# A change to a kernel

A Trainium2 kernel in raw Bass. Each change is traced through the code before it is run; then its result is given, and at the end why.

## The inputs

From the reference program:

~~~python
D_MODEL = 1024
BATCH = 1
SEQ = 256
DEPTH = 2
GRID_W = 64
N_MIXERS = 3
N_A = len(range(0, DEPTH, N_MIXERS))
N_B = len(range(1, DEPTH, N_MIXERS))
N_C = len(range(2, DEPTH, N_MIXERS))
NA_HEADS = 16
NA_HEAD_DIM = D_MODEL // NA_HEADS
NA_KH = 8
NA_KW = 16
MLA_HEADS = 16
MLA_NOPE = 64
MLA_ROPE = 32
MLA_V = D_MODEL // MLA_HEADS
MLA_Q_RANK = 256
MLA_KV_RANK = 256
ROPE_THETA = 10000.0
Q_BLOCK = 128
HG_EXPAND = 128
HG_HEADS = D_MODEL // HG_EXPAND
HG_F = HG_EXPAND
HG_V = D_MODEL // HG_HEADS
HG_CHUNK = 64
PEER_HEADS = 8
PEER_NKEYS = 128
PEER_EXPERTS = PEER_NKEYS * PEER_NKEYS
PEER_DK = 256
PEER_TOPK = 16
PEER_TOK_BLOCK = 128
NORM_EPS = 1e-5
DN_ALPHA = (2.0 * DEPTH) ** 0.25
DN_BETA = (8.0 * DEPTH) ** -0.25
kernel_name = 'hybrid_natten_mla_hgrn2_peer_encoder'
F32 = jnp.float32
_drawn_inputs = setup_inputs
def setup_inputs(seed: int = 0) -> dict:
    key = jax.random.key(seed)
    ks = jax.random.split(key, 24)
    nrm = lambda k, shape, scale: jax.random.normal(k, shape, F32) * scale
    D = D_MODEL
    return {
        'x': nrm(ks[0], (BATCH, SEQ, D), 1.0),
        'na_w_in': nrm(ks[1], (N_A, D, 3 * D), D ** -0.5),
        'na_rel_bias': nrm(ks[2], (N_A, NA_HEADS, 2 * NA_KH - 1, 2 * NA_KW - 1), 0.1),
        'na_w_out': nrm(ks[3], (N_A, D, D), DN_BETA * D ** -0.5),
        'mla_w_in': nrm(ks[4], (N_B, D, MLA_Q_RANK + MLA_KV_RANK + MLA_ROPE), D ** -0.5),
        'mla_q_norm': 1.0 + nrm(ks[5], (N_B, MLA_Q_RANK), 0.01),
        'mla_kv_norm': 1.0 + nrm(ks[6], (N_B, MLA_KV_RANK), 0.01),
        'mla_w_q_up': nrm(ks[7], (N_B, MLA_Q_RANK, MLA_HEADS * (MLA_NOPE + MLA_ROPE)), MLA_Q_RANK ** -0.5),
        'mla_w_kv_up': nrm(ks[8], (N_B, MLA_KV_RANK, MLA_HEADS * (MLA_NOPE + MLA_V)), MLA_KV_RANK ** -0.5),
        'mla_w_out': nrm(ks[9], (N_B, MLA_HEADS * MLA_V, D), DN_BETA * (MLA_HEADS * MLA_V) ** -0.5),
        'hg_w_in': nrm(ks[10], (N_C, D, 5 * D), D ** -0.5),
        'hg_lower_bound': nrm(ks[11], (DEPTH, 2, D), 0.1),
        'hg_norm': 1.0 + nrm(ks[12], (N_C, D), 0.01),
        'hg_w_out': nrm(ks[13], (N_C, D, D), DN_BETA * D ** -0.5),
        'peer_w_q': nrm(ks[14], (DEPTH, D, PEER_HEADS * PEER_DK), D ** -0.5),
        'peer_sub_keys': nrm(ks[15], (DEPTH, 2, PEER_NKEYS, PEER_DK // 2), (PEER_DK // 2) ** -0.5),
        'peer_u': nrm(ks[16], (DEPTH, PEER_EXPERTS, D), D ** -0.5),
        'peer_v': nrm(ks[17], (DEPTH, PEER_EXPERTS, D), DN_BETA * PEER_HEADS ** -0.5),
        'ln_mix_g': 1.0 + nrm(ks[18], (DEPTH, D), 0.01),
        'ln_mix_b': nrm(ks[19], (DEPTH, D), 0.01),
        'ln_ffn_g': 1.0 + nrm(ks[20], (DEPTH, D), 0.01),
        'ln_ffn_b': nrm(ks[21], (DEPTH, D), 0.01),
    }
def setup_inputs(seed=0):
    import zlib
    import numpy as np
    out = dict(_drawn_inputs(seed))
    spreads = {}
    factors = {'na_rel_bias': 5.534,
     'mla_q_norm': 8.0,
     'mla_kv_norm': 8.0,
     'ln_mix_g': 3.257,
     'ln_mix_b': 3.187,
     'ln_ffn_g': 3.67,
     'ln_ffn_b': 3.413}
    for name, (base, spread) in spreads.items():
        noise = np.random.default_rng([zlib.crc32(name.encode()), seed]).standard_normal(out[name].shape)
        drawn = base * np.exp(spread * noise) if base else spread * noise
        out[name] = __import__('jax').numpy.asarray(drawn.astype(out[name].dtype))
    for name, factor in factors.items():
        out[name] = (out[name] * factor).astype(out[name].dtype)
    return out
~~~

## The kernel

This version passes the check below. Parts that the changes do not touch are left out, as marked.

~~~python
import concourse.bass as bass
from concourse import mybir
from contextlib import ExitStack
P = 128
D = 1024
TOK = 256
TILES = TOK // P
DK = D // P
LAYERS = 2
ALPHA = (2.0 * LAYERS) ** 0.25
EPS = 1e-5
GRID_W = 64
# ... lines 13 to 15 left out
PAIRS = HEADS // 2
HD = 64
PAIR = 2 * HD
NA_SCALE = HD ** -0.5
RANK = 256
RK = RANK // P
ROPE = 32
QW = HD + ROPE
KVW = 2 * HD
# ... lines 25 to 34 left out
RING = 8
# ... lines 36 to 45 left out
TOP = 8
# ... lines 47 to 51 left out
SPAN = 160
REST = TOK - SPAN
BY_STORE = [0, 4, 1, 5, 2, 6, 3, 7]
SEEN = [(0, SPAN), (REST, TOK)]
def program(nc, xT, na_w, na_bias, na_w_out, mla_latkv, mla_latq, mla_qn, mla_qr, mla_qs, mla_kn, mla_vu,
# ... lines 57 to 63 left out
    with ExitStack() as ctx:
        def sb(name, shape, dt=f32):
            return ctx.enter_context(nc.sbuf_tensor(name, shape, dt))
        def sem(name):
            return ctx.enter_context(nc.semaphore(name))
# ... lines 69 to 73 left out
        cols = sb("cols", [P, 2 * 3 * DK + 2 * RK])
        g_col = cols[:, 0:3 * DK].rearrange("p (n k) -> p n k", n=3)
        b_col = cols[:, 3 * DK:6 * DK].rearrange("p (n k) -> p n k", n=3)
        norm_col = cols[:, 6 * DK:]
        cos_sin = sb("cos_sin", [P, 2 * TOK])
        cos_t, sin_t = cos_sin[:, 0:TOK], cos_sin[:, TOK:]
        rope_k = sb("rope_k", [P, TILES, 2, ROPE])
        xh = sb("xh", [P, D])
        hT = sb("hT", [P, DK, TOK])
        ln_stats = sb("ln_stats", [P, 2, 6])
        ln_mv = sb("ln_mv", [P, 2])
        ln_std = sb("ln_std", [P, 1])
        ln_rstd = sb("ln_rstd", [P, 1])
        uv = sb("uv", [P, RING, 2, D])
        line = uv[:, :, :, :].rearrange("p s h d -> p (s h) d")
        out_rows = sb("out_rows", [P, D])
        diag = sb("diag", [P, DIAGS, P])
        bias_room = sb("bias", [P, D])
        bias = bias_room[:, 0:BIAS_RING * 2 * SPAN].rearrange("p (b i n) -> p b i n", b=BIAS_RING, i=2)
        Kt = sb("Kt", [P, PAIRS, TOK])
        V = sb("V", [P, TILES, D])
        QQ = sb("QQ", [P, TILES, PAIRS, P])
# ... lines 96 to 101 stand in the diff
        cT_kv = sb("cT_kv", [P, RK, P])
        cT_q = sb("cT_q", [P, RK, P])
        rope_a = sb("rope_a", [P, 2, P])
        rope_b = sb("rope_b", [P, 2, P])
        c_ss = sb("c_ss", [P, 2])
        c_std = sb("c_std", [P, 2])
        c_rstd = sb("c_rstd", [P, 1])
        probs = [sb(f"probs{i}", [P, 2, TOK]) for i in range(2)]
        probsT = [sb(f"probsT{i}", [P, 2, TILES, P]) for i in range(2)]
        oT_pair = sb("oT", [P, 2, P])
        oT = [oT_pair[:, i, :] for i in range(2)]
        own_nmax = sb("own_nmax", [P, HEADS])
        own_sum = sb("own_sum", [P, HEADS])
        new_nmax = sb("new_nmax", [P, HEADS])
        new_sum = sb("new_sum", [P, HEADS])
        joint_nmax = new_nmax
        own_shift = sb("own_shift", [P, HEADS])
        own_scale = own_shift
        joint_sum = sb("joint_sum", [P, HEADS])
        joint_rsum = joint_sum
        squares = probs[0][:, 0, :]
# ... lines 123 to 127 left out
        w_latkv = sb("w_latkv", [P, DK, LATKV])
        w_latq = sb("w_latq", [P, DK, RANK])
# ... lines 130 to 143 left out
        through = [kept[h][c] for h in (2, 3, 5) for c in range(2)]
# ... lines 145 to 173 left out
        vsum = sb("vsum", [P, D])
        own_out = vsum
        mixed = [rope_a[:, :, :].rearrange("p a n -> p (a n)"), rope_b[:, :, :].rearrange("p a n -> p (a n)")]
        y01 = ctx.enter_context(nc.psum_tensor("y01", [P, TILES, 2, 512], f32))
        px = ctx.enter_context(nc.psum_tensor("px", [P, 2, 512], f32))
        spare = ctx.enter_context(nc.psum_tensor("spare", [P, 2, 512], f32))
        Y = [y01[:, t, :, :] for t in range(TILES)]
        B = {2: y01[:, 1, 0, :], 3: y01[:, 1, 1, :], 4: px[:, 0, :], 5: px[:, 1, :], 6: spare[:, 0, :], 7: spare[:, 1, :]}
        s_const = sem("constants_made"); s_pool = sem("pool_step")
        s_xT = [sem(f"xT_half_loaded{i}") for i in range(2)]; s_keys = sem("keysT_loaded"); s_small = sem("small_tables_loaded")
        s_latkv = sem("latent_kv_weights_loaded"); s_latq = sem("latent_q_weights_loaded")
        s_kn = sem("k_up_weights_loaded"); s_vu = sem("v_up_weights_loaded"); s_qn = sem("q_up_weights_loaded")
        s_qrs = sem("q_rope_weights_loaded"); s_rows = sem("ln_rows_loaded")
        s_line = [sem(f"line_item_landed{i}") for i in range(LINE)]
        s_through = [sem(f"value_or_out_rows_landed{i}") for i in range(THROUGH)]
        s_k6 = sem("rest_of_keys6_projected")
        s_pair = {j: [sem(f"pair{j}_weights_landed{i}") for i in range(2)] for j in whole_pair}
        s_side = sem("side_rows_landed"); s_split = {n: sem(f"out_rows_in_two_places_landed{n}") for n in (PAIRS + 7, 3 * PAIRS + 3, 3 * PAIRS + 7)}
        s_qn_again = sem("q_up_weights_landed_again"); s_qrs_again = sem("q_rope_weights_landed_again")
        s_ahead = {n: sem(f"out_rows_ahead_landed{n}") for n in [PAIRS, PAIRS + 1, 3 * PAIRS + 1, 3 * PAIRS + 2] + [2 * l * PAIRS + PAIRS + 4 + i for l in range(LAYERS) for i in range(HELD)]}
        s_select = sem("row_selectors_made")
        s_bias = [sem(f"bias_landed{i}") for i in range(BIAS_RING)]
# ... lines 196 to 202 stand in the diff
        s_joint = sem("joint_row_max_ready"); s_new = sem("new_exps_and_scales_done"); s_mixed = sem("parts_joined")
        s_first_half = sem("first_half_of_sums_done"); s_var = sem("ln_var_ready"); s_std = sem("ln_std_ready"); s_xhat = sem("ln_xhat_ready")
        s_css = sem("latent_squares"); s_cstd = sem("latent_std"); s_cn = sem("latents_normed")
        s_hT = [sem(f"hT_chunks_stored_half{i}") for i in range(2)]
        s_px = sem("px_ready")
        s_gates = sem("gates_ready"); s_bd = sem("best_minus_max"); s_be = sem("best_exp"); s_top = sem("experts_chosen"); s_top8 = sem("first_experts_chosen"); s_best = sem("top_expert_chosen")
        s_uv = [sem(f"expert_rows_landed{i}") for i in range(RING)]
        s_dot = sem("dot_done"); s_gelu = sem("gelu_done"); s_wts = sem("weights_ready")
        s_vrow = sem("v_row_added_by_vector")
        s_diag = sem("diag_ready"); s_acc = sem("v_accumulated")
        s_last = sem("last_norm_ready"); s_out = sem("out_stored")
        block = ctx.enter_context(nc.Block())
        def norm_no(layer, ffn_norm, tile):
            return 4 * layer + 2 * ffn_norm + tile
        def pair_no(layer, tile, j):
            return (2 * layer + tile) * PAIRS + j
        def row_no(layer, g, k):
            return layer * STEPS + g * TOPK + k
        def on_vector(layer, g, k):
            if g < PH - 1:
                if layer == 0 and g == 0:
# ... lines 224 to 244 left out
        line_no["K", 6] = LINE - 1
        for j in range(PAIRS):
            line_no["O", 2 * PAIRS + j] = LINE + j
        def rest_bank(j):
            return 6 if j in whole_pair else 2 + j % 2
# ... lines 250 to 256 left out
        room_ahead = {PAIRS: xh[:, :], PAIRS + 1: QQ[:, 0, :, :].rearrange("p j n -> p (j n)"),
# ... lines 258 to 261 left out
        split_room = {PAIRS + 7: [latkv_tail, half_row[:, :]], 3 * PAIRS + 3: [latkv_tail, QQ[:, 1, QUADS:, :].rearrange("p j n -> p (j n)")],
                      3 * PAIRS + 7: [half_row[:, :], cos_sin[:, :]]}
        select = [rope_a[:, i, :] for i in range(2)]
        side_no = {("Q", 6): 0}
# ... lines 266 to 270 left out
        job = {}
# ... lines 272 to 282 left out
        def _(pe):
            T = nc.tensor
            def bank_free(b):
                if fills[b]:
                    pe.wait_ge(s_free[b], fills[b])
            def filled(b, name):
                fills[b] += 1
                job[name] = fills[b]
# ... lines 291 to 299 left out
            def item(part, j):
# ... lines 301 to 305 left out
                return w.rearrange("p (k n) -> p k n", k=DK)
# ... lines 307 to 319 left out
            def spread_ln_row(i):
# ... lines 321 to 323 left out
                bank_free(7)
                T.matmul(B[7], select[i // 2], out_rows[:, i % 2 * 512:(i % 2 + 1) * 512], start=True, stop=True)\
                 .then_inc(s_full[7], 1)
                filled(7, ("row", i))
# ... lines 328 to 332 left out
            def project(part, j, b, w, width):
                for k in range(DK):
                    if (part, j, k) == ("K", 0, DK // 2):
                        pe.wait_ge(s_xT[1], 16)
                    last = T.matmul(B[b][:, 0:width], w[:, k, :], hT[:, k, 0:width], start=(k == 0), stop=(k == DK - 1))
                last.then_inc(s_full[b], 1)
                filled(b, (part, j))
            def rest_of_keys(j):
                b = rest_bank(j)
                w = item("K", j)
                bank_free(b)
                for k in range(DK):
                    last = T.matmul(B[b][:, 0:REST], w[:, k, :], hT[:, k, SPAN:TOK], start=(k == 0), stop=(k == DK - 1))
                if j == 6:
                    last.then_inc(s_k6, 1)
            def rest_of_queries(j):
                b = rest_bank(j)
                w = item("Q", j)
                for k in range(DK):
                    last = T.matmul(B[b][:, P:2 * P], w[:, k, :], hT[:, k, P:TOK], start=(k == 0), stop=(k == DK - 1))
                last.then_inc(s_full[b], 1)
                filled(b, ("rest", j))
            def project_v(j, w, some):
                if some[0] == (0, 0):
                    bank_free(3)
                for t, k in some:
                    last = T.matmul(B[3][:, t * P:(t + 1) * P], hT[:, k, t * P:(t + 1) * P], w[:, k, :],
                                    start=(k == 0), stop=(k == DK - 1))
                if some[-1] == (TILES - 1, DK - 1):
                    last.then_inc(s_full[3], 1)
                    filled(3, ("V", j))
# ... lines 364 to 377 stand in the diff
                    last.then_inc(s_full[6], 1)
# ... lines 379 to 389 stand in the diff
                if i == 1:
                    last.then_inc(s_full[b], 1)
                    filled(b, ("S", n, i))
                else:
                    last.then_inc(s_sc0, 1)
            def own_scores(d, h, b):
                e, i = divmod(h, 2)
                if h == 0:
                    bank_free(b)
                else:
                    pe.wait_ge(s_own_head, 3 * d + h)
                at = (1 - i) * HD + e * ROPE
                dst = B[b][:, h * P:(h + 1) * P]
                T.matmul(dst, Q_blocks[i * HD:(i + 1) * HD, 2 * d + e, i, :], Kt[i * HD:(i + 1) * HD, 2 * d + e, 0:P],
                         start=True, stop=False)
                last = T.matmul(dst, Q_blocks[at:at + ROPE, 2 * d + e, i, :], kpe[at:at + ROPE, 0:P], start=False, stop=True)
                if h < 3:
                    last.then_inc(s_own_head, 1)
                else:
                    last.then_inc(s_full[b], 1)
                    filled(b, ("QS", 0, d))
            def new_scores(d, b):
                bank_free(b)
# ... lines 413 to 417 left out
                filled(b, ("QS", 1, d))
            def quad_transposes(keys, d, b, scores_in):
                pe.wait_ge(s_free[scores_in], job["QS", keys, d])
                bank_free(b)
# ... lines 422 to 425 left out
                filled(b, ("QT", keys, d))
            def quad_values(keys, d, b, transposed_in):
                pe.wait_ge(s_free[transposed_in], job["QT", keys, d])
                bank_free(b)
                p = quad(probsT[d % 2][:, :, :, :].rearrange("p i k q -> p (i k q)"))
                for h in range(4):
                    at = (4 * d + h) * HD
                    last = T.matmul(B[b][:, h * HD:(h + 1) * HD], p[:, h, :], V[:, keys, at:at + HD], start=True, stop=True)
                last.then_inc(s_full[b], 1)
                filled(b, ("QV", keys, d))
            def mixed_transposes(d, b):
                pe.wait_ge(s_mixed, d + 1)
                bank_free(b)
# ... lines 439 to 441 left out
                filled(b, ("MT", d))
            def transposes(n):
                b = t_bank[n // PAIRS]
                pe.wait_ge(s_prob, softmax_no(n) + 1)
                bank_free(b)
# ... lines 447 to 451 left out
                filled(b, ("T", n))
            def weighted_values(n):
                b, j = pv_bank[n // PAIRS], n % PAIRS
                pe.wait_ge(s_free[t_bank[n // PAIRS]], job["T", n])
                bank_free(b)
                for i in range(2):
                    for kt in range(TILES):
                        at = j * PAIR + i * HD
                        last = T.matmul(B[b][i * HD:(i + 1) * HD, 0:P], V[:, kt, at:at + HD],
                                        probsT[n % 2][:, i, kt, :], start=(kt == 0), stop=(kt == TILES - 1))
                last.then_inc(s_full[b], 1)
                filled(b, ("PV", n))
            def out_product(n, w):
# ... lines 465 to 475 left out
                last.then_inc(s_y, 1)
            def norm_transposes(n, half, b):
                pe.wait_ge(s_xhat, 2 * n + half + 1)
                bank_free(b)
# ... lines 480 to 483 left out
                filled(b, ("LN", n, half))
# ... lines 485 to 493 left out
            def load_px(layer, t):
                for b in (4, 5):
                    bank_free(b)
                for k in range(DK):
                    last = T.transpose(px[:, k // 4, (k % 4) * P:(k % 4 + 1) * P], hT[:, k, t * P:(t + 1) * P], ident[:, :])
                last.then_inc(s_px, 1)
            def queries(layer, g, c, b, fresh=None):
                t = g // PH
                pe.wait_ge(s_kept[g % PH], 32 * (layer + 1))
                w = kept[g % PH][c].rearrange("p (k n) -> p k n", k=DK)
                if c == 0:
                    bank_free(b)
# ... lines 506 to 510 left out
                if c == 1:
                    last.then_inc(s_full[b], 1)
                    filled(b, ("q", layer, g))
            def key_scores(layer, g, qb, b):
                pe.wait_ge(s_free[qb], job["q", layer, g])
                bank_free(b)
# ... lines 517 to 520 left out
                filled(b, ("ks", layer, g))
            def latents_kv(t, b, some, fresh=None):
                if some[0] == 0:
                    pe.wait_ge(s_latkv, 16)
                    bank_free(b)
                for k in some:
                    if fresh:
                        hT_chunk_ready(*fresh, k)
                    last = T.matmul(B[b][:, 0:LATKV], hT[:, k, t * P:(t + 1) * P], w_latkv[:, k, :],
                                    start=(k == 0), stop=(k == DK - 1))
                if some[-1] == DK - 1:
                    last.then_inc(s_full[b], 1)
                    filled(b, ("lat", latent_no(t, 0)))
            def latents_q(t, b, some):
                if some[0] == 0:
                    pe.wait_ge(s_latq, 16)
                    bank_free(b)
                for k in some:
                    last = T.matmul(B[b][:, 0:RANK], hT[:, k, t * P:(t + 1) * P], w_latq[:, k, :],
                                    start=(k == 0), stop=(k == DK - 1))
                if some[-1] == DK - 1:
                    last.then_inc(s_full[b], 1)
                    filled(b, ("lat", latent_no(t, 1)))
            def latents_transposed(t, query, b):
                n = latent_no(t, query)
                pe.wait_ge(s_cn, n + 1)
                bank_free(b)
# ... lines 548 to 553 left out
                filled(b, ("cT", n))
            def latT_ready(t, query, b):
                pe.wait_ge(s_free[b], job["cT", latent_no(t, query)])
            def up_k(t, half, b):
                pe.wait_ge(s_kn, 16)
                bank_free(b)
# ... lines 560 to 564 left out
                filled(b, ("upK", t, half))
            def up_v(t, half, b):
                pe.wait_ge(s_vu, 16)
                bank_free(b)
# ... lines 569 to 572 left out
                filled(b, ("upV", t, half))
            def up_q(t, half, b):
# ... lines 575 to 578 left out
                bank_free(b)
# ... lines 580 to 585 left out
                filled(b, ("upQ", t, half))
            def up_qpe(t, half, b):
# ... lines 588 to 591 left out
                bank_free(b)
# ... lines 593 to 599 left out
                filled(b, ("qpe", t, half))
# ... lines 601 to 617 left out
            def side(layer, at):
# ... lines 619 to 622 left out
                if 0 <= j < PAIRS:
                    if r in (0, 1):
                        if layer == 0:
                            scores_na(n, r)
                        else:
                            if r == 0:
                                bank_free(6)
# ... lines 630 to 642 left out
                if layer and at in (3, 5):
                    if at == 3:
                        bank_free(2)
                        bank_free(3)
                    seed(1, (at - 3) // 2)
                if layer == 0:
# ... lines 649 to 654 left out
                    if at in (7, 9):
                        if at == 7:
                            bank_free(2)
                            bank_free(3)
# ... lines 659 to 739 left out
                queries(layer, 0, 1, 4)
                pe.wait_ge(s_keys, 16 * (layer + 1))
                key_scores(layer, 0, 4, 7)
                if layer == 0:
                    rest_of_queries(0)
                    for j in range(1, 4):
                        rest_of_keys(j)
                        rest_of_queries(j)
                    load_px(layer, 0)
                    rest_of_keys(6)
                for half in range(2):
                    seed(0, half)
                if layer == 0:
                    return
                up_q(1, 1, 3)
                for half in range(2):
                    up_qpe(1, half, 2 + half)
                load_px(layer, 0)
            pe.wait_ge(s_const, 4)
            for _ in range(AWAKE):
                T.matmul(B[7][:, 0:P], ident[:, :], alpha_ident[:, :], start=True, stop=True)
# ... lines 761 to 771 stand in the diff
            for half in range(2):
                seed(0, half)
            scores_and_values(0)
            for j in range(PAIRS):
                if j + 1 < PAIRS:
                    for part, b in (("K", 4), ("Q", 5)):
                        w = item(part, j + 1)
                        bank_free(b)
                        project(part, j + 1, b, w, width[part])
                transposes(j)
                if j + 1 < PAIRS:
                    scores_and_values(j + 1)
                else:
                    out_product(j - 1, halves(through_item("O", j - 1)))
                pe.wait_ge(s_free[3], job["V", j])
                weighted_values(j)
                if 0 < j < PAIRS - 1:
                    out_product(j - 1, halves(through_item("O", j - 1)))
            out_product(PAIRS - 1, halves(through_item("O", PAIRS - 1)))
            first_tile(0)
            peer(0)
            ffn1 = norm_no(0, 1, 1)
# ... lines 794 to 798 left out
            latents_q(1, 7, range(DK))
# ... lines 800 to 840 left out
        def _(sp):
# ... lines 842 to 847 left out
            def through_load(part, j, src):
                n = through_no[part, j]
                if n >= THROUGH:
                    before = [name for name, no in through_no.items() if no == n - THROUGH][0]
                    if before[0] == "O":
                        sp.wait_ge(s_y, before[1] + 1)
# ... lines 854 to 856 left out
            def side_load(src, *name):
                n = side_no[name]
                if n == 1:
                    sp.wait_ge(s_full[rest_bank(6)], job["rest", 6])
                elif n > 1:
                    held = [other[1] for other, no in side_no.items() if no == n - 1][0]
                    sp.wait_ge(s_y, held + 1)
# ... lines 864 to 867 left out
            def bias_load(n):
                if n >= BIAS_RING:
                    sp.wait_ge(s_free[6], job["S", n - BIAS_RING])
                sp.dma_start(bias[:, n % BIAS_RING, :, :], na_bias[n // PAIRS, n % PAIRS]).then_inc(s_bias[n % BIAS_RING], 16)
            def na_load(j):
                for part, s in (("K", 0), ("Q", 1)):
# ... lines 874 to 890 left out
            line_load("K", 0, na_w[0, 0])
            xT_load(1)
            line_load("Q", 0, na_w[0, 1])
# ... lines 894 to 919 left out
            sp.wait_ge(s_y, PAIRS - 3)
            kept_load(0, 5)
            sp.wait_ge(s_full[6], job["S", PAIRS - 1])
# ... lines 923 to 926 left out
            sp.wait_ge(s_y, PAIRS - 2)
            kept_load(0, 2)
            sp.wait_ge(s_y, PAIRS)
# ... lines 930 to 932 left out
            def layer_loads(layer):
                w_o = mla_w_out if layer else na_w_out
                for j in range(PAIRS):
# ... lines 936 to 940 left out
                    if layer == 0 and j < len(LATE):
                        sp.wait_ge(s_full[rest_bank(LATE[j])], job["rest", LATE[j]])
                        kept_load(0, (4, 6, 7)[j])
                if layer:
                    sp.wait_ge(s_y, 4 * PAIRS)
# ... lines 946 to 972 left out
            sp.wait_ge(s_free[6], job["S", 2 * PAIRS - 1])
# ... lines 974 to 981 left out
                kept_load(1, h)
            after_transposes(norm_no(1, 0, 0))
            ahead_load(3 * PAIRS + 1, mla_w_out[1])
            sp.wait_ge(s_free[3], job["qpe", 1, 1])
            half_load(3 * PAIRS + 7, mla_w_out[7], 1)
            layer_loads(1)
            for t in range(TILES):
                for c in range(2):
                    sp.wait_ge(s_last, 2 * t + c + 1)
                    by_column = out[0, :, c * 512:(c + 1) * 512].rearrange("(r w) d -> w r d", r=ROWS)
                    sp.dma_start(by_column[t * P // ROWS:(t + 1) * P // ROWS, :, :], xh[:, c * 512:(c + 1) * 512])\
                      .then_inc(s_out, 16)
            sp.wait_ge(s_out, 32 * TILES)
        @block.gpsimd
        def _(pool):
            pool.memset(ident[:, :], 0.0).then_inc(s_pool, 1)
            pool.memset(alpha_ident[:, :], 0.0).then_inc(s_pool, 1)
            pool.memset(eps_col[:, :], EPS).then_inc(s_const, 1)
            pool.iota(iota16[:, :], [[1, TOPK]], base=0, channel_multiplier=0,
                      allow_small_or_imprecise_dtypes=True).then_inc(s_const, 1)
            pool.wait_ge(s_pool, 2)
            pool.affine_select(out=ident[:, :], in_=ident[:, :], compare_op=ALU.not_equal, fill=1.0,
                               base=0, pattern=[[-1, P]], channel_multiplier=1).then_inc(s_const, 1)
            pool.affine_select(out=alpha_ident[:, :], in_=alpha_ident[:, :], compare_op=ALU.not_equal,
                               fill=ALPHA, base=0, pattern=[[-1, P]], channel_multiplier=1).then_inc(s_const, 1)
            uv_table = peer_uv.rearrange("l e d -> (l e) d")
            for layer in range(LAYERS):
                if layer:
                    pool.wait_ge(s_acc, acc_no(STEPS - RING + 6))
                    pool.memset(uv[:, 4, :, :], 0.0).then_inc(s_zero, 1)
                    pool.wait_ge(s_zero, 1)
                    pool.wait_ge(s_free[3], job["cT", latent_no(1, 0)])
                    for i in range(2):
                        for e in range(2):
                            row = (1 - i) * HD + e * ROPE
                            pool.tensor_copy(K_quads[row:row + ROPE, :, e, i, :],
                                             kpe[row:row + ROPE, P:TOK].unsqueeze(1).broadcast_to([ROPE, QUADS, P]))\
                                .then_inc(s_kpe_blocks, 1)
                for g in range(GROUPS):
                    if g:
                        pool.wait_ge(s_top, layer * GROUPS + g + 1)
                    else:
                        pool.wait_ge(s_best, layer + 1)
                    for k in range(TOPK):
                        n = row_no(layer, g, k)
                        if g == 0 and k == 1:
                            pool.wait_ge(s_top8, layer + 1)
                        if g == 0 and k == TOP:
                            pool.wait_ge(s_top, layer * GROUPS + 1)
# ... lines 1031 to 1038 left out
                        elif OWN <= n < RING - 1:
                            pool.wait_ge(s_full[rest_bank(n - OWN)], job["rest", n - OWN])
# ... lines 1041 to 1043 left out
                                                bass.IndirectOffsetOnAxis(ap=expert[:, g % UNITS, k:k + 1], axis=0))\
                            .then_inc(s_uv[n % RING], 16)
        @block.scalar
        def _(act):
            A = nc.scalar
            fetched = []
            def fetch_table(func):
                n = len(fetched)
                A.activation(ahead[:, n:n + 1], eps_col[:, :], func)
                fetched.append(func)
            def norm_std(n):
                act.wait_ge(s_var, n + 1)
                A.activation(ln_std[:, :], ln_mv[:, 1:2], ACT.Sqrt, bias=eps_col[:, :]).then_inc(s_std, 1)
            def norm_store(n, b):
                t, cols_no = n % 2, n // 2
                act.wait_ge(s_full[b], job["LN", n, 0])
                for k in range(4):
                    A.activation(hT[:, k, t * P:(t + 1) * P], B[b][:, k * P:(k + 1) * P], ACT.Identity,
                                 scale=g_col[:, cols_no, k:k + 1], bias=b_col[:, cols_no, k:k + 1])\
                     .then_inc(s_hT[0] if k < 3 else s_free[b], 1)
            def store_k(j):
                act.wait_ge(s_full[4], job["K", j])
# ... lines 1066 to 1072 stand in the diff
                A.activation(Kt[:, j, SPAN:TOK], B[b][:, 0:REST], ACT.Copy)
                A.activation(QQ[:, 1, j, :], B[b][:, P:2 * P], ACT.Copy, scale=NA_SCALE).then_inc(s_free[b], 1)
            def exps_na(n):
                act.wait_ge(s_max, n + 1)
                seen = slice(*SEEN[n // PAIRS])
                for i in range(2):
                    last = A.activation(probs[n % 2][:, i, seen], probs[n % 2][:, i, seen], ACT.Exp,
                                        bias=nmax[:, n % 2, i:i + 1], accum_out=row_sum[:, n % 2, i:i + 1])
                last.then_inc(s_exp, 1)
            def exps_mla(n):
                act.wait_ge(s_max, softmax_no(n) + 1)
                for i in range(2):
                    last = A.activation(probs[n % 2][:, i, :], B[6][:, i * TOK:(i + 1) * TOK], ACT.Exp,
                                        bias=nmax[:, n % 2, i:i + 1], accum_out=row_sum[:, n % 2, i:i + 1])
                last.then_inc(s_free[6], 1)
            def quad_exps(d, b, nmax_of, sum_of):
                p = quad(probs[d % 2][:, :, :].rearrange("p i n -> p (i n)"))
                for h in range(4):
                    col = slice(4 * d + h, 4 * d + h + 1)
                    last = A.activation(p[:, h, :], B[b][:, h * P:(h + 1) * P], ACT.Exp,
                                        bias=nmax_of[:, col], accum_out=sum_of[:, col])
                last.then_inc(s_free[b], 1)
# ... lines 1095 to 1097 left out
            def new_exps(d):
                act.wait_ge(s_joint, d + 1)
                quad_exps(d, S_BANK[d], joint_nmax, new_sum)
                four = slice(4 * d, 4 * d + 4)
                A.activation(own_scale[:, four], own_shift[:, four], ACT.Exp).then_inc(s_new, 1)
            def store_quad_probsT(keys, d, b):
# ... lines 1104 to 1106 left out
                A.activation(probsT[d % 2][:, :, :, :].rearrange("p i k q -> p (i k q)"), B[b], ACT.Copy)\
                 .then_inc(s_free[b], 1)
            def store_own_out(d):
                act.wait_ge(s_full[7], job["QV", 0, d])
                A.activation(own_out[:, 4 * HD * d:4 * HD * (d + 1)], B[7][:, 0:4 * HD], ACT.Copy).then_inc(s_free[7], 1)
            def store_mixedT(d):
                b = M_BANK[d]
                act.wait_ge(s_full[b], job["MT", d])
                act.wait_ge(s_y, pair_no(1, 0, max(2 * d - 2, 0)))
                A.activation(oT_quad[d % 2][:, :, :].rearrange("p e q -> p (e q)"), B[b][:, 0:2 * P], ACT.Copy).then_inc(s_free[b], 1)
            def store_probsT(n):
                b = t_bank[n // PAIRS]
                act.wait_ge(s_full[b], job["T", n])
                A.activation(probsT[n % 2][:, :, :, :].rearrange("p i k q -> p (i k q)"), B[b], ACT.Copy)\
                 .then_inc(s_free[b], 1)
            def store_oT(n):
                b = pv_bank[n // PAIRS]
                act.wait_ge(s_full[b], job["PV", n])
                if n >= 2:
                    act.wait_ge(s_y, n - 1)
                A.activation(oT[n % 2][:, :], B[b][:, 0:P], ACT.Copy).then_inc(s_free[b], 1)
            def store_queries(layer, g, b):
                act.wait_ge(s_full[b], job["q", layer, g])
                A.activation(qT[:, :, :], B[b][:, 0:2 * DKEY].rearrange("p (c n) -> p c n", c=2), ACT.Copy)\
                 .then_inc(s_free[b], 1)
            def store_key_scores(layer, g, b):
# ... lines 1133 to 1135 left out
                A.activation(key_scores_sb[:, g % 2, :, :], B[b][:, 0:2 * KEYS].rearrange("p (c n) -> p c n", c=2),
                             ACT.Copy).then_inc(s_free[b], 1)
            def gate_exp(layer, g):
                act.wait_ge(s_bd, layer * GROUPS + g + 1)
                A.activation(best_e[:, :], best_d[:, :], ACT.Exp).then_inc(s_be, 1)
            def latent_std(t, query, b):
                n = latent_no(t, query)
                act.wait_ge(s_full[b], job["lat", n])
                A.activation(squares[:, :], B[b][:, 0:RANK], ACT.Square, accum_out=c_ss[:, query:query + 1]).then_inc(s_css, 1)
                act.wait_ge(s_css, n + 1)
                A.activation(c_std[:, query:query + 1], c_ss[:, query:query + 1], ACT.Sqrt, scale=1.0 / RANK, bias=eps_col[:, :]).then_inc(s_cstd, 1)
            def store_up_k(t, half, b):
                act.wait_ge(s_full[b], job["upK", t, half])
                if t:
                    A.activation(K_blocks[0:HD, 4 * half:4 * half + 4, 0, :], B[b][0:HD, :].rearrange("p (j n) -> p j n", j=4),
                                 ACT.Copy)
                    act.wait_ge(s_kblocks, half + 1)
                A.activation(Kt[:, 4 * half:4 * half + 4, t * P:(t + 1) * P], B[b].rearrange("p (j n) -> p j n", j=4),
                             ACT.Copy).then_inc(s_free[b], 1)
            def store_up_v(t, half, b):
                act.wait_ge(s_full[b], job["upV", t, half])
                A.activation(V[:, t, half * 512:(half + 1) * 512], B[b], ACT.Copy).then_inc(s_free[b], 1)
            def store_up_q(t, half, b):
                act.wait_ge(s_full[b], job["upQ", t, half])
                four = B[b].rearrange("p (j n) -> p j n", j=4)
                if t:
                    A.activation(Qm[:, 4 * half:4 * half + 4, :], four, ACT.Copy, scale=MLA_SCALE).then_inc(s_free[b], 1)
                    return
                for i in range(2):
                    rows = slice(i * HD, (i + 1) * HD)
                    last = A.activation(Q_blocks[rows, 4 * half:4 * half + 4, i, :], four[rows, :, :], ACT.Copy, scale=MLA_SCALE)
                last.then_inc(s_free[b], 1)
            def store_ln_row(i):
                act.wait_ge(s_full[7], job["row", i])
                A.activation((g_row, b_row)[i // 2][:, i % 2 * 512:(i % 2 + 1) * 512], B[7], ACT.Copy).then_inc(s_free[7], 1)
            def weigh(layer, g, k):
# ... lines 1172 to 1175 left out
                A.activation(act_hid[:, k:k + 1], hid[:, k:k + 1], ACT.Gelu).then_inc(s_gelu, 1)
                act.wait_ge(s_gelu, n + 1)
                A.activation(wts[:, k:k + 1], act_hid[:, k:k + 1], ACT.Copy, scale=gate[:, g % UNITS, k:k + 1]).then_inc(s_wts, 1)
# ... lines 1179 to 1183 left out
                A.activation(diag[:, acc_no(n) % DIAGS, :], ident[:, :], ACT.Copy, scale=wts[:, k:k + 1]).then_inc(s_diag, 1)
# ... lines 1185 to 1300 left out
            fetch_table(ACT.Exp)
            act.wait_ge(s_zero, 1)
            for half in range(2):
                store_up_k(1, half, 4 + half)
            new_exps(0)
            new_exps(1)
            store_up_v(1, 0, 2)
            store_quad_probsT(1, 0, T_BANK[0])
            store_quad_probsT(1, 1, T_BANK[1])
            new_exps(2)
            store_quad_probsT(1, 2, T_BANK[2])
            store_mixedT(0)
            store_mixedT(1)
            new_exps(3)
            fetch_table(ACT.Sqrt)
            store_quad_probsT(1, 3, T_BANK[3])
            for d in (2, 3):
                store_mixedT(d)
            first_tile(1)
            peer(1)
            fetch_table(ACT.Sqrt)
            norm_std(norm_no(1, 1, 1))
# ... lines 1323 to 1328 stand in the diff
                if n >= 2:
                    dve.wait_ge(s_full[7], job["T", n - 2])
                if n in (0, 1):
                    V_.memset(probs[n][:, :, SPAN:TOK], 0.0)
                if n in (PAIRS, PAIRS + 1):
                    V_.memset(probs[n % 2][:, :, 0:REST], 0.0)
                seen = slice(*SEEN[n // PAIRS])
                V_.tensor_tensor(probs[n % 2][:, :, seen], B[6][:, 0:2 * SPAN].rearrange("p (i n) -> p i n", i=2),
                                 bias[:, n % BIAS_RING, :, :], ALU.add).then_inc(s_free[6], 1)
                dve.drain()
                V_.tensor_reduce(nmax[:, n % 2, :], probs[n % 2][:, :, seen], X, ALU.max, negate=True).then_inc(s_max, 1)
            def softmax_mla(n):
                dve.wait_ge(s_full[6], job["S", n, 1])
                V_.tensor_reduce(nmax[:, n % 2, :], B[6].rearrange("p (i n) -> p i n", i=2), X, ALU.max,
                                 negate=True).then_inc(s_max, 1)
            def own_max(d):
                dve.wait_ge(s_full[7], job["QS", 0, d])
                V_.tensor_reduce(own_nmax[:, 4 * d:4 * d + 4], quad(B[7]), X, ALU.max, negate=True).then_inc(s_own, 1)
            def joint_max(d):
                four = slice(4 * d, 4 * d + 4)
                dve.wait_ge(s_full[S_BANK[d]], job["QS", 1, d])
                V_.tensor_reduce(new_nmax[:, four], quad(B[S_BANK[d]]), X, ALU.max, negate=True)
# ... lines 1351 to 1354 left out
            def scale_own(d):
                four = slice(4 * d, 4 * d + 4)
# ... lines 1357 to 1360 left out
                V_.tensor_tensor(mixed[d % 2].rearrange("p (h n) -> p h n", h=4),
                                 own_out[:, 4 * HD * d:4 * HD * (d + 1)].rearrange("p (h n) -> p h n", h=4),
                                 own_scale[:, four].unsqueeze(2).broadcast_to([P, 4, HD]), ALU.mult)
# ... lines 1364 to 1367 left out
            def join(d):
                four = slice(4 * d, 4 * d + 4)
# ... lines 1370 to 1372 left out
                V_.tensor_tensor(mixed[d % 2], B[b][:, 0:4 * HD], mixed[d % 2], ALU.add).then_inc(s_free[b], 1)
                dve.drain()
                heads = mixed[d % 2].rearrange("p (h n) -> p h n", h=4)
                V_.tensor_tensor(heads, heads, joint_rsum[:, four].unsqueeze(2).broadcast_to([P, 4, HD]), ALU.mult)\
                  .then_inc(s_mixed, 1)
            def normalise(n, seen):
                if n < 2 * PAIRS:
                    dve.wait_ge(s_exp, n + 1)
                else:
                    dve.wait_ge(s_free[6], job["S", n, 1])
# ... lines 1383 to 1386 left out
                last.then_inc(s_prob, 1)
# ... lines 1388 to 1405 left out
            def norm_store(n, b):
                t, cols_no = n % 2, n // 2
                dve.wait_ge(s_full[b], job["LN", n, 1])
                for k in range(4, DK):
                    V_.tensor_scalar(hT[:, k, t * P:(t + 1) * P], B[b][:, (k - 4) * P:(k - 3) * P],
                                     g_col[:, cols_no, k:k + 1], b_col[:, cols_no, k:k + 1], ALU.mult, ALU.add)\
                      .then_inc(s_hT[1] if k < DK - 1 else s_free[b], 1)
            def last_norm(n, t):
# ... lines 1414 to 1416 left out
                for c in range(2):
                    half = slice(c * 512, (c + 1) * 512)
# ... lines 1419 to 1423 left out
                for c in range(2):
                    half = slice(c * 512, (c + 1) * 512)
# ... lines 1426 to 1449 left out
            def pair_top16(layer):
                pair_sums(cand[:, :, :], TOPK)
                key_numbers(layer, slice(0, TOPK))
# ... lines 1453 to 1464 left out
            def expert_numbers(g, some, width, skip, done):
# ... lines 1466 to 1478 left out
                chosen = slice(some.start + skip, some.stop)
                V_.tensor_copy(expert[:, g % UNITS, chosen], pick[:, chosen]).then_inc(done, 1)
            def first_choice(layer):
                scores = [B[7][:, c * KEYS:(c + 1) * KEYS] for c in range(2)]
                block, rest = vsum[:, 0:TOP * TOP], vsum[:, TOP * TOP:2 * TOP * TOP]
# ... lines 1484 to 1491 left out
                key_numbers(layer, slice(0, TOP))
# ... lines 1493 to 1496 left out
                expert_numbers(0, slice(0, TOP), TOP, 1, s_top8)
# ... lines 1498 to 1500 left out
                V_.match_replace(rest, best[:, 0:8], block, NEG)
# ... lines 1502 to 1509 left out
                key_numbers(layer, slice(TOP, TOPK))
                V_.tensor_copy(cand[:, 0:TOP, 0:TOP], rest.rearrange("p (a b) -> p a b", a=TOP))
# ... lines 1512 to 1518 left out
                expert_numbers(0, slice(TOP, TOPK), TOPK, 0, s_top)
# ... lines 1520 to 1553 left out
            def rope_q(t, half, b):
                dve.wait_ge(s_full[b], job["qpe", t, half])
                src = B[b].rearrange("p (e x n) -> p e x n", e=2, x=2)
                where = slice(t * P, (t + 1) * P)
# ... lines 1558 to 1568 left out
                by_quad = QQ[:, half, :, :].rearrange("p (d e i) n -> p d e i n", e=2, i=2)
                for i in range(2):
                    for e in range(2):
                        rows = slice((1 - i) * HD + e * ROPE, (1 - i) * HD + (e + 1) * ROPE)
                        last = V_.tensor_tensor(by_quad[rows, :, e, i, :], rope_a[rows, :, :], rope_b[rows, :, :], ALU.add)
                last.then_inc(s_free[b], 1)
            def store_k_blocks(half, b):
                dve.wait_ge(s_zero, 1)
                dve.wait_ge(s_full[b], job["upK", 1, half])
                V_.tensor_copy(K_blocks[HD:P, 4 * half:4 * half + 4, 1, :], B[b][HD:P, :].rearrange("p (j n) -> p j n", j=4))\
                  .then_inc(s_kblocks, 1)
            def dot(layer, g, k):
                n = row_no(layer, g, k)
                dve.wait_ge(s_uv[n % RING], 16 * (n // RING + 1))
                rows = uv[:, n % RING, 0, :].rearrange("p (c n) -> p c n", c=2)
                V_.tensor_tensor_reduce(out=rows, in0=px[:, :, :], in1=rows, scale=1.0, scalar=0.0,
                                        op0=ALU.mult, op1=ALU.add, accum_out=hid[:, k:k + 1]).then_inc(s_dot, 1)
            def add_on_vector(layer, g, k):
                rows = uv[:, row_no(layer, g, k) % RING, 1, :]
                dve.wait_ge(s_wts, row_no(layer, g, k) + 1)
                dve.drain()
                if vrow_no(row_no(layer, g, k)) == vrow_no(row_no(layer, g - g % PH, 0)):
                    if g >= PH:
                        dve.wait_ge(s_folded, 1)
                    V_.tensor_scalar(vsum[:, :], rows, wts[:, k:k + 1], None, ALU.mult).then_inc(s_vrow, 1)
                else:
                    V_.scalar_tensor_tensor(out=vsum[:, :], in0=rows, scalar=wts[:, k:k + 1], in1=vsum[:, :],
                                            op0=ALU.mult, op1=ALU.add).then_inc(s_vrow, 1)
            def side(layer, at):
                j, r = divmod(at - START, EVERY)
                n = pair_no(layer, 1, j)
                if 0 <= j < PAIRS:
# ... lines 1601 to 1605 left out
                    if r == 7:
                        normalise(n, slice(0, TOK) if layer else slice(*SEEN[1]))
                if at == 103:
                    norm_stats(norm_no(layer, 0, 1), 1, s_y, pair_no(layer, 1, PAIRS))
# ... lines 1610 to 1615 left out
                if g + 1 < GROUPS:
# ... lines 1617 to 1621 left out
                    if k == first + 4:
                        expert_numbers(g + 1, slice(0, TOPK), TOPK, 0, s_top)
# ... lines 1624 to 1659 left out
            def first_tile(layer):
                mix0 = norm_no(layer, 0, 0)
                norm_stats(mix0, 0, s_y, pair_no(layer, 0, PAIRS))
# ... lines 1663 to 1674 left out
            normalise(0, slice(*SEEN[0]))
            store_v(0)
            for j in range(1, PAIRS):
                softmax_na(j)
                normalise(j, slice(*SEEN[0]))
# ... lines 1680 to 1717 left out
def laid_out(inputs):
# ... lines 1719 to 1721 left out
    laid['xT'] = a['x'][0][token_order()].T.reshape(DK, P, TOK).transpose(1, 0, 2)
    w = a['na_w_in'][0].reshape(DK, P, 3, PAIRS, PAIR)
# ... lines 1724 to 1728 left out
    seen = (c[None, :] >= first[:, None]) & (c[None, :] < first[:, None] + NA_KW)
# ... lines 1730 to 1733 left out
    laid['na_bias'] = _np.stack([table[t, ..., first:end] for t, (first, end) in enumerate(SEEN)])
# ... lines 1735 to 1742 left out
    laid['mla_qn'] = w[..., 0:HD].reshape(P, RK, PAIRS, PAIR)
    w_rope = w[..., HD:].reshape(P, RK, QUADS, 2, 2, ROPE).transpose(0, 1, 2, 4, 3, 5)
# ... lines 1745 to 1748 left out
    laid['mla_kn'] = w[..., 0:HD].reshape(P, RK, PAIRS, PAIR)
    laid['mla_vu'] = w[..., HD:].reshape(P, RK, D)
    laid['mla_w_out'] = a['mla_w_out'][0].reshape(PAIRS, P, D)
    laid['peer_w_q'] = a['peer_w_q'].reshape(LAYERS, DK, P, PH, 2, DKEY).transpose(0, 3, 4, 2, 1, 5)\
# ... lines 1753 to 1787 left out
~~~

## The check

Each version is built for the chip and then run in the instruction-level simulator with its race detector on. The run must end, and the outputs must be finite and agree with the reference within bounds. A version can fail by a data race, a semaphore race, a deadlock, NaN or inf, wrong values, a read of memory that it has not written, or a refusal by the build. The simulator fills memory that was never written with NaN and refuses most reads of bytes that still belong to an earlier tile.

## Change 1, to the kernel above

~~~diff
--- before.py
+++ after.py
@@ -96,6 +96,7 @@
         Qm = QQ[:, 0, :, :]
         qpe = QQ[:, 1, 0:QUADS, :]
         kpe = sb("kpe", [P, TOK])
+        Q_two = QQ[:, 0, 0:2, :]
         Q_blocks = QQ[:, :, :, :].rearrange("p t j n -> p (t j) n").rearrange("p (j i) n -> p j i n", i=2)
         K_blocks = uv[:, 4, :, :].rearrange("p h d -> p (h d)").rearrange("p (j i n) -> p j i n", j=PAIRS, i=2)
         K_quads = uv[:, 4, :, :].rearrange("p h d -> p (h d)").rearrange("p (d e i n) -> p d e i n", d=QUADS, e=2, i=2)
@@ -196,7 +197,7 @@
         s_kept = [sem(f"kept_queries_landed{h}") for h in range(PH)]
         s_full = {b: sem(f"bank{b}_filled") for b in B}
         s_free = {b: sem(f"bank{b}_read") for b in B}
-        s_sc0 = sem("first_head_scores_done"); s_max = sem("row_max_ready"); s_exp = sem("exp_done"); s_prob = sem("probs_ready"); s_y = sem("out_product_done")
+        s_sc0 = sem("first_head_scores_done"); s_halves = sem("other_head_rows_zeroed"); s_max = sem("row_max_ready"); s_exp = sem("exp_done"); s_prob = sem("probs_ready"); s_y = sem("out_product_done")
         s_zero = sem("blocks_zeroed"); s_kpe_blocks = sem("rope_keys_in_blocks"); s_kblocks = sem("key_blocks_stored"); s_ckv = sem("latent_keys_transposed")
         s_folded = sem("vector_sum_joined")
         s_own_head = sem("own_head_scored"); s_own = sem("own_row_max_ready")
@@ -364,14 +365,10 @@
             def scores_na(n, i):
                 t, j = n // PAIRS, n % PAIRS
                 if i == 0:
-                    if t == 0:
-                        pe.wait_ge(s_free[4], job["K", j])
-                        pe.wait_ge(s_free[5], job["Q", j])
-                    else:
-                        pe.wait_ge(s_free[rest_bank(j)], job["rest", j])
+                    pe.wait_ge(s_free[rest_bank(j)], job["rest", j])
                     bank_free(6)
                 else:
-                    pe.wait_ge(s_sc0, n + 1)
+                    pe.wait_ge(s_sc0, n - PAIRS + 1)
                 last = T.matmul(B[6][:, i * SPAN:(i + 1) * SPAN], QQ[i * HD:(i + 1) * HD, t, j, :],
                                 Kt[i * HD:(i + 1) * HD, j, slice(*SEEN[t])], start=True, stop=True)
                 if i == 1:
@@ -379,11 +376,22 @@
                     filled(6, ("S", n))
                 else:
                     last.then_inc(s_sc0, 1)
+            def scores_by_blocks(j):
+                pe.wait_ge(s_free[4], job["K", j])
+                pe.wait_ge(s_free[5], job["Q", j])
+                if j == 0:
+                    pe.wait_ge(s_halves, 2)
+                bank_free(6)
+                for i in range(2):
+                    last = T.matmul(B[6][:, i * SPAN:(i + 1) * SPAN], Q_two[:, i, :], Kt[:, j, slice(*SEEN[0])],
+                                    start=True, stop=True)
+                last.then_inc(s_full[6], 1)
+                filled(6, ("S", j))
             def scores_mla(n, i, b, at):
                 j = n % PAIRS
                 dst = B[b][:, at:at + TOK]
                 if i == 1:
-                    pe.wait_ge(s_sc0, n - PAIRS + 1)
+                    pe.wait_ge(s_sc0, n - 2 * PAIRS + 1)
                 row = (1 - i) * HD + j % 2 * ROPE
                 T.matmul(dst, Qm[i * HD:(i + 1) * HD, j, :], Kt[i * HD:(i + 1) * HD, j, :], start=True, stop=False)
                 last = T.matmul(dst, qpe[row:row + ROPE, j // 2, :], kpe[row:row + ROPE, :], start=False, stop=True)
@@ -761,11 +769,10 @@
             pe.wait_ge(s_xT[0], 16)
             steps = [(t, k) for t in range(TILES) for k in range(DK)]
             def scores_and_values(j):
-                scores_na(j, 0)
                 w = through_item("V", j).rearrange("p (k n) -> p k n", k=DK)
-                project_v(j, w, steps[0:1])
-                scores_na(j, 1)
-                project_v(j, w, steps[1:])
+                project_v(j, w, steps[0:DK])
+                scores_by_blocks(j)
+                project_v(j, w, steps[DK:])
             width = {"K": SPAN, "Q": P}
             project("K", 0, 4, item("K", 0), width["K"])
             project("Q", 0, 5, item("Q", 0), width["Q"])
@@ -1066,7 +1073,10 @@
                 A.activation(Kt[:, j, 0:SPAN], B[4][:, 0:SPAN], ACT.Copy).then_inc(s_free[4], 1)
             def store_q(j):
                 act.wait_ge(s_full[5], job["Q", j])
-                A.activation(QQ[:, 0, j, :], B[5][:, 0:P], ACT.Copy, scale=NA_SCALE).then_inc(s_free[5], 1)
+                for i in range(2):
+                    rows = slice(i * HD, (i + 1) * HD)
+                    last = A.activation(Q_two[rows, i, :], B[5][rows, 0:P], ACT.Copy, scale=NA_SCALE)
+                last.then_inc(s_free[5], 1)
             def store_rest(j):
                 b = rest_bank(j)
                 act.wait_ge(s_full[b], job["rest", j])
@@ -1323,6 +1333,8 @@
         @block.vector
         def _(dve):
             V_ = nc.vector
+            for i in range(2):
+                V_.memset(Q_two[(1 - i) * HD:(2 - i) * HD, i, :], 0.0).then_inc(s_halves, 1)
             def softmax_na(n):
                 dve.wait_ge(s_full[6], job["S", n])
                 dve.wait_ge(s_bias[n % BIAS_RING], 16 * (n // BIAS_RING + 1))
~~~

### Trace

1. Hunks in order.
- Names: `Q_two = QQ[:, 0, 0:2, :]`, [128, 2, 128], an alias with no new bytes.
- Semaphores: `s_halves` added.
- `scores_na`: the t == 0 waits go, and the second head waits for `n - PAIRS + 1`.
- `scores_by_blocks(j)` added: bank 6, Q_two, Kt, `s_halves`, `s_full[6]`. In `scores_mla` the wait becomes `n - 2 * PAIRS + 1`.
- `scores_and_values`: project_v (bank 3) is split 8 + 8 around the scores.
- `store_q`: two ACT writes into Q_two in place of one into QQ[:, 0, j, :].
- Vector start: two memsets of Q_two, each +1 on `s_halves`.

2. Who writes every byte of Q_two before the first read? For i=0 the memset covers rows `(1-0)*64:(2-0)*64` = 64:128 of slot 0. For i=1 it covers rows 0:64 of slot 1. `store_q` writes rows 0:64 of slot 0 and rows 64:128 of slot 1. Together that is all 128 rows of both slots. The memset and store rows are disjoint, so no order between Vector and Scalar is needed. At j=0 the tensor engine waits `s_halves` >= 2, which only the second of two increments satisfies, and `s_free[5]` >= job["Q", 0], which comes after the second ACT write. The first read therefore has both writers behind it.

3. Legality. The memsets are fp32 in SBUF, 64 partitions from start 64 and from start 0. The ACT reads `B[5][rows, 0:P]` have 64 partitions starting at 0 or 64, with the output on the same rows. The matmul takes Q_two[:, i, :] as a 128x128 stationary and Kt[:, j, 0:160] as moving, giving 128 x 160 at columns 0:160 and 160:320 of bank 6. That is 1280 bytes, inside one 2 KiB bank.

4. Arithmetic. For i=0 rows 64:128 of the stationary are zero, so the product is the sum over the first 64 rows, as `QQ[0:64, 0, j]` with `Kt[0:64, j]` gave. For i=1 the upper rows contribute alone. The zeroed rows meet Kt rows that `store_k` writes for all 128 partitions at columns 0:SPAN, so no unwritten NaN is multiplied. The scale NA_SCALE is kept. Values agree.

5. Is the removed wait between the two heads needed? Formerly head 0 used array rows 0:64 and head 1 rows 64:128 into one bank. The Trainium skill's PSUM page says different row tiles may not write one bank together. Both matmuls now contract over all 128 rows, so both are one full row tile. Each has `start=True`: the second clears written-bits of bank 6 but not data, and nothing accumulates onto head 0 afterwards. The vector engine reads bank 6 only after `s_full[6]`, attached to the second matmul. This removal leaves no collision.

6. Slot reuse: can `store_q(j+1)` overwrite Q_two while scores of pair j still read it? Formerly each pair had its own QQ slot; now all eight share one. Tensor order:
- before the loop: project Q 0, then scores_and_values(0) with scores S0;
- trip j=0: project K1, Q1, transposes(0), scores_and_values(1) with S1;
- trip j=3: project K4, Q4, transposes, then S4;
- trip j=6: project Q7, then S7. Trip j=7 projects nothing.
`store_q(1)` starts with `act.wait_ge(s_full[5], job["Q", 1])`, and that increment rides on the last matmul of Q1, issued after S0. The skill's TensorE page states that matmuls start and complete in program order, so its completion implies S0 has finished reading. The same holds for Q4 after S3 and Q7 after S6. Could the weight load for S(j+1) be pulled ahead of the new queries? S(j+1) sits behind `pe.wait_ge(s_free[5], job["Q", j+1])`, a wait at the sequencer. Both directions are ordered.

7. Does anything else read the old QQ[:, 0, j] for j >= 2? The tile-0 attention reads now come only from `scores_by_blocks`. `scores_na` is called in `side` with n = pair_no(layer, 1, j), so t=1 and QQ[:, 1, j], written by `store_rest`. The ahead row for PAIRS+1 fills QQ[:, 0]; the printed wait nearby is `s_full[6]` >= job["S", PAIRS-1], issued after S7, so all Q_two reads would be over. The exact load line is left out, but the change only narrows use of the region to slots 0:2 until that same S7. Layer-1 uses of QQ come later.

8. `s_sc0` counts. Increments formerly came from n=0..15, sixteen. Now `scores_na` runs for n=8..15, eight. At n=8 the wait is 1, after its own head-0 increment; at n=11 it is 4; at n=15 it is 8. `scores_mla` for the second tile of layer 1 runs n=24..31: n=24 waits 24-16+1 = 9, against 8 earlier increments plus its own; n=31 waits 16. The old numbers were 17 to 24, each lower by exactly 8. No count is out of reach or satisfied early.

9. project_v split. `steps[0:8]` is t=0, k=0..7; it begins with (0,0), so `bank_free(3)` runs once. `steps[8:]` is t=1, ending at (1,7), so the `s_full[3]` increment and `filled` occur once. Columns 0:128 complete before columns 128:256 start, so the second start harms no open group. The scores between them target bank 6.

10. Deadlock: scores of pair j now stand behind the V weights and bank 3. Formerly the second head stood behind both as well, after `project_v(j, w, steps[0:1])`, and `s_full[6]` came only from it. Vector runs `store_v(0)` before `softmax_na(1)`, and it frees bank 3 on V0, whose t=1 part follows S0 with no wait of its own. The V part waits on no softmax of the same pair. `s_halves` comes from the first Vector instructions, with nothing before them. No cycle closes.

11. Bank 6 bookkeeping. `filled(6, ("S", j))` once per pair matches job["S", n] in `softmax_na` and `bias_load` for n=j. `bank_free(6)` waits for the previous softmax add. The removed K and Q waits reappear in `scores_by_blocks`. The t=1 branch keeps its rest-bank wait.

12. Weighing. No step ended in a fault. The riskiest new access is the ACT overwrite of Q_two for pair j+1 against the score matmuls of pair j. It is closed by `act.wait_ge(s_full[5], job["Q", j])` together with in-order matmul completion. What remains is the left-out load lines around QQ. The forecast is that the version passes.

Verdict before the run: it passes the check (chance of passing: 92 in 100).

### Result

The version passed the check. It also gave the right result on a Trainium2 chip.

## Why change 1 passed

A near version failed with a data race:

~~~text
RaceCondition: Serialization hazard (Pool instruction with Q7 core 4 writing SBUF partitions 64-79 then Pool instruction with Q7 core 0 writing SBUF partitions 64-79): the earlier instruction is Pool instruction #11 and engine Pool is only synchronized with Pool instructions through #6 when the current instruction issues; two Q7 cores both reading, or both writing, the same 16 SBUF partitions at the same time can corrupt data and hang the Pool engine (seen on trn2 hardware). Make the Pool engine wait for the earlier instruction's completion before it issues the current one.
Earlier instruction:
[cut]
~~~

From that version to this one:

~~~diff
--- before.py
+++ after.py
@@ -1012,6 +1012,4 @@
             pool.affine_select(out=alpha_ident[:, :], in_=alpha_ident[:, :], compare_op=ALU.not_equal,
                                fill=ALPHA, base=0, pattern=[[-1, P]], channel_multiplier=1).then_inc(s_const, 1)
-            for i in range(2):
-                pool.memset(Q_two[(1 - i) * HD:(2 - i) * HD, i, :], 0.0).then_inc(s_halves, 1)
             uv_table = peer_uv.rearrange("l e d -> (l e) d")
             for layer in range(LAYERS):
@@ -1336,4 +1334,6 @@
         def _(dve):
             V_ = nc.vector
+            for i in range(2):
+                V_.memset(Q_two[(1 - i) * HD:(2 - i) * HD, i, :], 0.0).then_inc(s_halves, 1)
             def softmax_na(n):
                 dve.wait_ge(s_full[6], job["S", n])
~~~

The fragile place is the engine that zeroes the other head's rows. Here the line `V_.memset(Q_two[(1 - i) * HD:(2 - i) * HD, i, :], 0.0)` runs on Vector, so no Q7 core takes part. The tensor engine meets both zeroings through `pe.wait_ge(s_halves, 2)`.

The near version issued the same memset from Pool, straight after the two `affine_select` calls, with no wait between. Those calls start at partition 0, so core 4 writes partitions 64-79. The memset for i=0 starts at partition 64, and cores are counted from the operand's start, so core 0 writes 64-79. The message names exactly that pair of cores and partitions. Instruction #11 is likely the `affine_select` on `alpha_ident`. The last wait, `pool.wait_ge(s_pool, 2)`, comes before both selects and so cannot cover them. The deciding rule comes from the message: two Q7 cores must not both write the same 16 partitions at one time, even for different bytes. The Trainium skill's GPSIMD page supports the base of it: consecutive Pool instructions are no barrier between cores.

The reuse of `Q_two` holds separately: `act.wait_ge(s_full[5], job["Q", j])` follows the earlier score matmuls, since matmuls complete in program order.

The trace in hindsight. The forecast was right. Steps 2 and 6 decided it: all 128 rows of both slots have a writer ordered before the first read, and each overwrite follows the previous scores. The counts in step 8 recompute: eight increments from `scores_na`, then waits of 9 to 16. Step 3 checked the memset operands but did not weigh which engine issues them, which is what separates the near version. Step 7 rested partly on left-out load lines for `QQ`; the passing simulator run settles that doubt for the checker, and the chip run gave the right result.

To carry over. When a change adds a Pool compute instruction whose operand starts at a partition other than its Pool neighbour's, count the Q7 cores from each start and look for a completion wait between the two, even if they touch different tensors.
